# A change to a kernel

A Trainium2 kernel in Tile. Each change is traced through the code before it is run; then its result is given, and at the end why.

## The inputs

From the reference program:

~~~python
D_MODEL = 1024
BATCH = 1
SEQ = 256
DEPTH = 2
GRID_W = 64
CTX_LEN = 256
HEAD_DIM = 64
ATTN_SCALE = HEAD_DIM ** -0.5
CONV_A_CH = D_MODEL // 2
CONV_A_WIDTH = 31
CONV_B_CH = D_MODEL // 2
CONV_B_WIDTH = 3
CONV_SPLITS = [CONV_A_CH, 2 * CONV_A_CH, 2 * CONV_A_CH + CONV_B_CH, 2 * CONV_A_CH + 2 * CONV_B_CH]
CONV_IN_COLS = 2 * CONV_A_CH + 3 * CONV_B_CH
CONV_OUT_ROWS = CONV_A_CH + CONV_B_CH
GQA_Q_HEADS = (D_MODEL // 2) // HEAD_DIM
GQA_KV_HEADS = GQA_Q_HEADS // 4
NA_HEADS = (D_MODEL // 2) // HEAD_DIM
NA_WIN_ROWS = 8
NA_WIN_COLS = 16
Q_BLOCK = 128
ROPE_THETA = 10000.0
ROPE_AXIS_DIM = HEAD_DIM // 2
Q_COLS_C = GQA_Q_HEADS * HEAD_DIM
KV_COLS_C = GQA_KV_HEADS * HEAD_DIM
COLS_D = NA_HEADS * HEAD_DIM
ATTN_SPLITS = [Q_COLS_C, Q_COLS_C + KV_COLS_C, Q_COLS_C + 2 * KV_COLS_C,
               Q_COLS_C + 2 * KV_COLS_C + COLS_D, Q_COLS_C + 2 * KV_COLS_C + 2 * COLS_D]
ATTN_IN_COLS = Q_COLS_C + 2 * KV_COLS_C + 3 * COLS_D
N_GROUPS = 4
DEPTH_2 = 1
def setup_inputs(seed=0):
    out = dict(first_inputs(seed))
    for name, value in second_inputs(seed + 1).items():
        if name != "x":
            out[name + "_2"] = value
    return out
def setup_inputs(seed=0):
    import zlib
    import numpy as np
    out = dict(_drawn_inputs(seed))
    spreads = {}
    factors = {'ctx': 5.836,
     'ada_b': 4.859,
     'conv_a_dw_b': 8.0,
     'conv_a_ln_g': 8.0,
     'conv_a_ln_b': 8.0,
     'q_norm_g': 8.0,
     'k_norm_g': 8.0,
     'na_rel_bias': 8.0,
     'router_b1': 8.0,
     'router_b2': 8.0,
     'b_mod_2': 5.639,
     'norm1_g_2': 6.861,
     'ssm_a_re_2': 64.0,
     'ssm_a_im_2': 64.0,
     'ssm_log_dt_2': 64.0,
     'ssm_b_re_2': 64.0,
     'ssm_b_im_2': 64.0,
     'ssm_c_re_2': 64.0,
     'ssm_c_im_2': 64.0,
     'b_ssm_glu_2': 47.168,
     'kv_norm_g_2': 8.0,
     'idx_k_norm_g_2': 8.0,
     'norm2_g_2': 3.901}
    for name, (base, spread) in spreads.items():
        noise = np.random.default_rng([zlib.crc32(name.encode()), seed]).standard_normal(out[name].shape)
        drawn = base * np.exp(spread * noise) if base else spread * noise
        out[name] = jnp.asarray(drawn.astype(out[name].dtype))
    for name, factor in factors.items():
        out[name] = (out[name] * factor).astype(out[name].dtype)
    return out
~~~

## The kernel

This version passes the check below. Parts that the changes do not touch are left out, as marked.

~~~python
from collections import deque
from contextlib import ExitStack
from itertools import cycle
import numpy as np
import concourse.bass as bass
import concourse.tile as tile
from concourse import mybir
F32 = mybir.dt.float32
F32R = mybir.dt.float32r
I32 = mybir.dt.int32
U32 = mybir.dt.uint32
AF = mybir.ActivationFunctionType
# ... lines 13 to 16 left out
P = 128
# ... lines 18 to 39 left out
def constants():
# ... lines 41 to 67 left out
    attn = {k: parts.pop(k) for k in ("flip8", "wneg")}
    rope = {k: parts.pop(k) for k in ("cos", "sin")}
    late = {k: parts.pop(k) for k in ("causal", "pair", "eye32")}
# ... lines 71 to 79 left out
class Kernel:
    def __init__(self, ctx, tc, I, out, dbg=None):
# ... lines 82 to 94 left out
        self.cols = []
        self.build_stream()
    def build_stream(self):
# ... lines 98 to 121 left out
        def experts(l):
            for e in range(NE):
                if l and e == TABLES + 4:
                    st.append(("space", F32))
                for kind in ("gate", "up", "down"):
# ... lines 127 to 184 left out
    def early_slots(self, l):
        self.es_early = [ExitStack() for _ in range(2)]
# ... lines 187 to 195 left out
    def more_slots(self, pool, l, n):
        self.st_end = self.st_ends[l]
        for _ in range(n):
# ... lines 199 to 225 left out
    def load_expert(self, t, kind, l, i):
        if kind == "gate":
# ... lines 228 to 238 left out
    def w(self, kind):
# ... lines 240 to 242 left out
        return self.st_loaded.pop(i), i
    def done(self, *nums):
        for i in nums:
            slot = self.st_slot.pop(i)
# ... lines 247 to 250 left out
    def push(self, pre, pe):
        self.queue.append((pe, pre() if pre else None))
        while len(self.queue) > LEAD:
            self.pop()
    def pop(self):
        pe, got = self.queue.popleft()
        pe(got)
        self.step()
    def step(self):
        due = [f for n, f in self.deferred if n <= 1]
        self.deferred = [(n - 1, f) for n, f in self.deferred if n > 1]
        for f in due:
            f()
        self.tick()
    def after(self, n, f):
        self.deferred.append((n, f))
    def flush(self):
        while self.queue:
            self.pop()
        while self.deferred:
            self.step()
# ... lines 272 to 275 left out
    def slowly(self, g, first, n):
        for _ in range(first):
            yield
        for _ in g:
            for _ in range(n):
                yield
    def paced(self, g, n, m):
        i = 0
        for _ in g:
            yield
            i += 1
            if i % n == 0:
                for _ in range(m - n):
# ... lines 289 to 292 left out
    def split(self, w):
        return self.split_lo(w, self.split_hi(w))
# ... lines 295 to 307 left out
    def features(self, w, c0, n, xh, xl, T, post, bank=None, num=None, H=None):
        nk = w.shape[1]
        def pe(HL):
            H, L = HL
            for b in range((n + P - 1) // P):
                m = min(P, n - b * P)
                cs = slice(b * P, b * P + m)
                a = (bank or self.acc)()
                for k in range(nk):
                    self.mm(a[0:m, 0:T], H[:, k, cs], xh[:, k, 0:T], k == 0, False)
                    self.mm(a[0:m, 0:T], H[:, k, cs], xl[:, k, 0:T], False, False)
                    self.mm(a[0:m, 0:T], L[:, k, cs], xh[:, k, 0:T], False, k == nk - 1)
                post(c0 // P + b, a)
        ws = w[:, :, c0:c0 + n]
        self.push(lambda: self.split_lo(ws, H) if H is not None else self.split(ws), pe)
        if num is not None:
            self.done(num)
    def tokens(self, w, num, xh, xl, tiles, post, accs=None, first=True, last=True):
        nk, n = w.shape[1], w.shape[2]
        st = accs if accs is not None else {}
        def pe(HL, k):
            H, L = HL
            for t in tiles:
                if t not in st or (accs is None and k == 0):
                    st[t] = self.acc()
                ts = slice(t * P, (t + 1) * P)
                for j in range(2):
                    s, e = first and k + j == 0, last and k + j == nk - 1
                    self.mm(st[t][:, 0:n], xh[:, k + j, ts], H[:, j], s, False)
                    self.mm(st[t][:, 0:n], xl[:, k + j, ts], H[:, j], False, False)
                    self.mm(st[t][:, 0:n], xh[:, k + j, ts], L[:, j], False, e)
                if last and k == nk - 2:
                    post(t, st[t])
        for k in range(0, nk, 2):
            self.push(lambda k=k: self.split(w[:, k:k + 2]), lambda HL, k=k: pe(HL, k))
# ... lines 343 to 350 left out
    def pd(self):
        return self.ps.tile([P, 512], F32, tag="d", bufs=2, name="pd")
# ... lines 353 to 384 left out
        u = pool.tile([P, n], F32, tag=tag + "u", name="ru")
        self.ts(x, v, -0.5 * scale, OP.mult, -0.5 * eps_col, OP.add)
        self.act(u, x, AF.Sqrt, scale=-2.0)
        self.nc.vector.reciprocal(r, u)
        if n == 1:
            self.stt(u, r, x, r, OP.mult, OP.mult)
        else:
            self.tt(u, r, r, OP.mult)
            self.tt(u, u, x, OP.mult)
        self.stt(r, u, 1.5, r, OP.add, OP.mult)
        return r
    def setup(self):
        nc, I, cp = self.nc, self.I, self.cp
        self.tiny = cp.tile([P, 1], F32, name="tiny")
        nc.gpsimd.memset(self.tiny, 1.0)
        self.cc = cp.tile([P, 56], F32, name="cc")
        nc.gpsimd.memset(self.cc, 0.0)
        craw = cp.tile([P, 3, 8], F32, name="craw")
        for i, n in enumerate(("c", "c_ctx", "c_2")):
            a = I[n] if n == "c_ctx" else I[n][0]
            nc.sync.dma_start(craw[:, i], a.rearrange("(p k) -> p k", p=P))
        self.csb = cp.tile([P, CONST.shape[1]], F32, name="csb")
        nc.scalar.dma_start(self.csb, I["const"])
        self.modb = cp.tile([P, 3, 6, 8], F32, name="modb")
        self.modc = cp.tile([P, 3, 6, 8, 2], F32, name="modc")
        self.brow = self.modc.rearrange("p m s k i -> p (m s k i)")[0:16, 96:96 + P]
        nc.scalar.dma_start(self.brow, I["ada_b"][0, 0:2 * D].rearrange("(r c) -> r c", c=P))
        nc.scalar.dma_start(self.modb[:, 0:2].rearrange("p l s k -> p (l s) k")[:, 2:12],
                            I["ada_b"].rearrange("l (s p k) -> p (l s) k", s=6, p=P)[:, 2:12])
        for i, n in enumerate(("x", "ctx")):
            nc.sync.dma_start(self.x[:, 2 * i:2 * i + 2], I[n][0].rearrange("(t p) d -> p t d", p=P))
        self.st_fill()
        self.act(self.cc[:, 0:24].rearrange("p (k i) -> p i k", i=3), craw, AF.Silu)
        rows = self.rowsp = cp.tile([P, P], F32, name="rows")
        self.roff = {}
        o = 0
        for name in ("conv_a_dw_b", "conv_a_ln_g", "conv_a_ln_b", "conv_b_dw_w", "ssm_a_re_2", "ssm_a_im_2",
                     "ssm_d_2", "b_ssm_glu_2"):
            a = I[name][0]
            if len(a.shape) == 2:
                a = a.rearrange("a b -> (a b)")
            n = a.shape[0] // P
            nc.gpsimd.dma_start(rows[o:o + n], a.rearrange("(r c) -> r c", c=P))
            self.roff[name] = (o, n)
            o += n
        self.rows = rows[0:o]
    def setup2(self):
        nc, I, cp = self.nc, self.I, self.cp
        nc.gpsimd.dma_start(self.modb[:, 2], I["b_mod_2"][0].rearrange("(s p k) -> p s k", s=6, p=P))
        self.lncol = cp.tile([P, 4, 2, 8], F32, name="lncol")
        for i, n in enumerate(("ln1_g", "ln1_b", "ln2_g", "ln2_b")):
            nc.gpsimd.dma_start(self.lncol[:, i], I[n].rearrange("l (p k) -> p l k", p=P))
        self.gcol = cp.tile([P, 2, 8], F32, name="gcol")
        nc.gpsimd.dma_start(self.gcol[:, 0], I["norm1_g_2"][0].rearrange("(p k) -> p k", p=P))
        nc.gpsimd.dma_start(self.gcol[:, 1], I["norm2_g_2"][0].rearrange("(p k) -> p k", p=P))
        self.rowt = cp.tile([P, 80], F32, name="rowt")
        self.rb = cp.tile([P, 2], F32, name="rb")
        nc.gpsimd.memset(self.rb, 0.0)
        nc.gpsimd.dma_start(self.rb[0:4], I["router_b1"].rearrange("l n -> n l"))
        nc.gpsimd.dma_start(self.rb[4:36], I["router_b2"].rearrange("l n -> n l"))
        def turn():
            pt = self.pt()
            o = self.rows.shape[0]
            self.tr(pt[:, 0:o], self.rows)
            nc.vector.tensor_copy(self.rowt[:, 0:o], pt[:, 0:o])
        return turn
    def rcol(self, name, i):
        o, n = self.roff[name]
        return self.rowt[:, o + i:o + i + 1]
    def modsec(self, m, s, halves=(0, 1)):
        box = {}
        def pe(w, num, h, k):
            if k == 0:
                box["a"] = self.pd() if not self.held or len(self.held) < 2 else self.acc()
            a = box["a"]
            for j in range(4):
                self.mm(a[32 * j:32 * j + 32], self.cc[:, 3 * (k + j):3 * (k + j) + 32], w[:, k + j], k == 0, k == 4)
            if k == 4:
                self.done(num)
                def end(pool=None, bufs=1):
# ... lines 465 to 471 stand in the diff
            for k in (0, 4):
                yield None, lambda _, w=w, num=num, h=h, k=k: pe(w, num, h, k)
    def mods(self, m, sec):
        for s in sec:
            for p in self.modsec(m, s):
                self.push(*p)
    def hold(self, n):
        self.held = []
        self.fill(n)
    def release(self, pool):
        self.cols = []
        for end in self.held or ():
            end(pool, len(self.held))
        self.held = None
    def turn_cols(self):
        while self.cols:
            self.cols.pop()()
    def next_filler(self):
        while self.fillers:
            p = next(self.fillers[0], None)
            if p:
                return p
            self.fillers.popleft()
    def fill(self, n):
        ready = deque()
        for i in range(n + LEAD):
            p = self.next_filler() if i < n else None
            if p:
                ready.append((p[1], p[0]() if p[0] else None))
            if ready and (i >= LEAD or i >= n):
                pe, got = ready.popleft()
                pe(got)
                self.step()
    def fill_later(self, n):
        for _ in range(n):
            self.push(*self.next_filler())
    def modcol(self, row, m, s, hs):
        pt = self.pt()
        sel = self.c("cond")[:, 2:3] if m == 2 else self.c("cond")[:, 0:2]
        n = sel.shape[1]
        if isinstance(hs, int):
            for k in range(4):
                self.mm(pt[:, k * n:(k + 1) * n], row[:, k * P:(k + 1) * P], sel, True, True)
            ks = slice(4 * hs, 4 * hs + 4)
            b = self.modb[:, m, s, ks].unsqueeze(2).to_broadcast([P, 4, n])
            self.stt(self.modc[:, m, s, ks, 0:n], pt[:, 0:4 * n].rearrange("p (k i) -> p k i", i=n), float(s), b,
                     OP.add, OP.add)
            return
        for k in range(8):
            self.mm(pt[hs, k * n:(k + 1) * n], row.rearrange("m (p k) -> m k p", k=8)[:, k], sel, True, True)
        v = pt[hs, 0:8 * n].rearrange("p (k i) -> p k i", i=n)
        o = self.modc[hs, m, s, :, 0:n]
        b = self.modb[hs, m, s].unsqueeze(2).to_broadcast([64, 8, n])
        if s in (1, 4):
            self.stt(o, v, 1.0, b, OP.add, OP.add)
        else:
            self.tt(o, v, b, OP.add)
    def put(self, col):
        v = self.small.tile([P, 8], F32, tag="rowcol", bufs=5, name="rowcol")
        self.nc.vector.tensor_copy(v, col)
        d = self.dr.tile([P, 8], F32, tag="rowd", bufs=8, name="rowd")
        self.nc.gpsimd.dma_start(d, v)
        return d.rearrange("p k -> (p k)")
    def get(self, pool, d, tag, bufs=1):
        t = pool.tile([P, D], F32, tag=tag, bufs=bufs, name=tag)
        self.nc.gpsimd.dma_start(t, d.partition_broadcast(P))
        return t
    def row(self, pool, col, tag, bufs=1):
        return self.get(pool, self.put(col), tag, bufs)
    def load_bcast(self, pool, ap, tag, n=D):
        t = pool.tile([P, n], F32, tag=tag, name=tag)
        self.nc.gpsimd.dma_start(t, ap.partition_broadcast(P))
        return t
    def norm(self, pool, x, out):
        nc = self.nc
        st = pool.tile([P, 2, 6], F32, tag="bn", bufs=2, name="bn")
        mv = pool.tile([P, 2], F32, tag="mv", bufs=2, name="mv")
        for h in range(2):
            nc.vector.bn_stats(st[:, h], x[:, h * 512:(h + 1) * 512])
        nc.vector.bn_aggr(mv, st)
# ... lines 552 to 554 left out
    def fold(self, pool, l, i, m, s_sc, s_sh, n, tag):
        G = pool.tile([P, 2, 2, 8], F32, tag=tag, bufs=1, name=tag)
        g, b = self.lncol[:, i, l], self.lncol[:, i + 1, l]
        for j in range(n):
            self.tt(G[:, 0, j], g, self.modc[:, m, s_sc, :, j], OP.mult)
            self.tt(G[:, 1, j], b, self.modc[:, m, s_sc, :, j], OP.mult)
            self.tt(G[:, 1, j], G[:, 1, j], self.modc[:, m, s_sh, :, j], OP.add)
        return G
    def transposed(self, x, T, k, nk=8, bank=None):
        pt = (bank or self.pt)()
        for t in range(T):
            self.tr(pt[:, t * P:(t + 1) * P], x[:, t].rearrange("t (p k) -> t k p", k=nk)[:, k])
        return pt
    def affine(self, out, a, G, k, T, o=0, vector=0):
        for j in range((T + 1) // 2):
            cs = slice(j * S, (j + 1) * S)
            g, b = G[:, 0, j, k:k + 1], G[:, 1, j, k:k + 1]
            if (k + j + o) % 2 and not vector or vector == 2:
                self.act(out[:, cs], a[:, cs], AF.Identity, scale=g, bias=b)
            else:
                self.ts(out[:, cs], a[:, cs], g, OP.mult, b, OP.add)
    def prepare(self, pool, src, T, G, xh, xl, also=(), vector=0, k0=0, k1=8):
        v = {}
        for k in range(k0, k1 + 2):
            if k < k1:
                v[k] = pool.tile([P, T * P], F32, tag="v", bufs=3 if T > 2 else 5, name="v")
                self.affine(v[k], src(k), G, k, T, vector=vector)
            if k in also:
                also[k]()
            if k0 < k <= k1:
                self.act(xh[:, k - 1], v[k - 1], AF.Copy)
            if k > k0 + 1:
                self.tt(xl[:, k - 2], v.pop(k - 2), xh[:, k - 2].bitcast(F32), OP.subtract)
    def conv(self):
        nc, I, tc = self.nc, self.I, self.tc
        with ExitStack() as es:
            self.hl = es.enter_context(tc.tile_pool(name="hl", bufs=LEAD + 1))
            pool = es.enter_context(tc.tile_pool(name="conv", bufs=1))
            x = self.x
            ones = pool.tile([P, P], F32, name="ones")
            nc.gpsimd.memset(ones, 1.0 / 512)
            xh = pool.tile([P, 8, 512], F32R, name="xh")
            xl = pool.tile([P, 8, 512], F32R, name="xl")
            ya = pool.tile([P, 4, 512], F32, name="ya")
            tmp = pool.tile([P, 4, 2, S], F32, name="tmp")
            es2 = ExitStack()
            cin = es2.enter_context(tc.tile_pool(name="cin", bufs=1))
            dwr = cin.tile([31, 512], F32, name="dwr")
            nc.gpsimd.dma_start(dwr, I["conv_a_dw_w"][0])
            raw = lambda k: (ya[:, k] if k < 4 else tmp[:, k - 4].rearrange("p s t -> p (s t)"))
            for k in range(8):
                pt = self.pt()
                for t in range(4):
                    self.tr(pt[:, t * P:(t + 1) * P], x[:, t, k * P:(k + 1) * P])
                self.copy(raw(k), pt)
            pt = self.pt()
            self.tr(pt[:, 0:16], self.brow)
            nc.vector.tensor_copy(self.modb[:, 0, 0:2].rearrange("p s k -> p (s k)"), pt[:, 0:16])
            for s in (1, 0):
                for p in self.modsec(0, s, (0,)):
                    self.push(*p)
            turn = self.setup2()
            dw = cin.tile([P, 4, 31], F32, name="dw")
            ypad = cin.tile([P, 4, 2, S + 30], F32, name="ypad")
            bpad = cin.tile([P, 2, 2, S + 2], F32, name="bpad")
            nc.gpsimd.memset(ypad, 0.0)
            nc.gpsimd.memset(bpad, 0.0)
            self.flush()
            G = pool.tile([P, 2, 2, 8], F32, name="G")
            def columns(h):
                ks = slice(4 * h, 4 * h + 4)
                for i in range(2):
                    nc.vector.tensor_copy(G[:, i, :, ks], self.modc[:, 0, 1 - i, ks].rearrange("p k j -> p j k"))
            def section(f):
                w, num = self.w("conv")
                def post(c, a):
                    self.after(2, lambda: f(c, a.rearrange("p (s t) -> p s t", s=2)))
                return lambda c, *bank: self.features(w, c * P, P, xh, xl, 512, post, *bank,
                                                      num=num if c == 3 else None)
            accs = {}
            def half(w, c, h, post=None):
                def pe(HL):
                    H, L = HL
                    if not h:
                        accs[c] = self.acc()
                    for k in range(4):
                        xk = 4 * h + k
                        self.mm(accs[c], H[:, k], xh[:, xk], not xk, False)
                        self.mm(accs[c], H[:, k], xl[:, xk], False, False)
                        self.mm(accs[c], L[:, k], xh[:, xk], False, xk == 7)
# ... lines 645 to 651 stand in the diff
            def taps(c):
                dg = cin.tile([P, TAPS, P], F32, tag="dg", bufs=1, name="dg")
                for j in range(TAPS):
                    self.act(dg[:, j], self.c("ident"), AF.Copy, scale=dw[:, c, j:j + 1])
                def products(_):
                    a = self.pd()
                    for j in range(TAPS):
                        self.mm(view(a.unsqueeze(1), 0), dg[:, j], ypad[:, c, :, j:j + S], j == 0, j == TAPS - 1)
                    def out():
                        self.act(ya[:, c], a, AF.Identity, bias=self.rcol("conv_a_dw_b", c))
                        ready.add(c)
                    self.after(2, out)
                self.push(None, products)
            def dwconv():
                n = 0
                for c in range(4):
                    v = view(ya, c)
                    while c not in ready:
                        yield
                    if c < 2:
                        self.ts(v, ypad[:, c, :, 0:S], dw[:, c, 0:1], OP.mult, self.rcol("conv_a_dw_b", c), OP.add)
                    for j in range(1 if c < 2 else TAPS, 31):
                        self.stt(v, ypad[:, c, :, j:j + S], dw[:, c, j:j + 1], v, OP.mult, OP.add)
                        n += 1
                        if n % 4 == 0:
                            yield
            def yb(c, a):
                self.tt(tmp[:, c], a, tmp[:, c], OP.mult)
            def convb(c, a):
                b = bpad[:, c % 2]
                self.tt(b[:, :, 1:1 + S], a, tmp[:, c], OP.mult)
                self.ts(tmp[:, c], b[:, :, 0:S], self.rcol("conv_b_dw_w", c), OP.mult)
                for j in range(1, 3):
                    self.stt(tmp[:, c], b[:, :, j:j + S], self.rcol("conv_b_dw_w", 4 * j + c), tmp[:, c],
                             OP.mult, OP.add)
            def gate(c, a):
                self.act(tmp[:, c], a, AF.Sigmoid)
            def value(c, a):
                self.tt(ypad[:, c, :, 15:15 + S], a, tmp[:, c], OP.mult)
                if c == 0:
# ... lines 692 to 711 stand in the diff
                else:
                    turn()
                    pt = self.pt()
                    for i in range(4):
                        self.tr(pt[:, i * 32:i * 32 + 31], dwr[:, i * P:(i + 1) * P])
                    nc.vector.tensor_copy(dw, pt[:, 0:P].rearrange("p (c j) -> p c j", c=4)[:, :, 0:31])
            mods = (p for s in (2, 3, 4) for p in self.modsec(0, s))
            for i, f in enumerate((lambda c, a: self.act(tmp[:, c], a, AF.Copy), convb, yb)):
                part = section(f)
                for c in range(4):
                    part(c)
                    self.push(*next(mods))
                    if (i, c) in ATAPS:
                        taps(ATAPS[i, c])
            self.push(None, lambda _: [self.parts(view(xh, 4 + c), view(xl, 4 + c), tmp[:, c]) for c in range(4)])
            self.flush()
            self.drain_bg()
            es2.close()
            mix = es.enter_context(tc.tile_pool(name="mix", bufs=1))
            g1 = [self.row(mix, self.modc[:, 0, 2, :, i], f"g1{i}") for i in range(2)]
            w, num = self.w("convo")
            self.fillers.append(self.modsec(0, 5))
            accs = {}
            m = self.pd()
            for c in range(4):
                self.mm(m, ones, ya[:, c], c == 0, c == 3)
            sq = tmp.rearrange("p c s t -> p c (s t)")
            for c in range(4):
                self.tt(ya[:, c], ya[:, c], m, OP.subtract)
                self.act(sq[:, c], ya[:, c], AF.Square)
            self.fill(1)
            m2 = self.pd()
            for c in range(4):
                self.mm(m2, ones, sq[:, c], c == 0, c == 3)
            self.fill(1)
            self.tokens(w[:, 4:8], None, xh[:, 4:8], xl[:, 4:8], range(4), None, accs, True, False)
            rs = pool.tile([P, 512], F32, tag="v", bufs=3, name="rs")
            self.ts(rs, m2, 1e-5, OP.add)
            self.act(rs, rs, AF.Sqrt)
            nc.vector.reciprocal(rs, rs)
            for c in range(4):
                self.tt(ya[:, c], ya[:, c], rs, OP.mult)
                self.act(ya[:, c], ya[:, c], AF.Silu, scale=self.rcol("conv_a_ln_g", c),
                         bias=self.rcol("conv_a_ln_b", c))
            for c in range(4):
                self.parts(xh[:, c], xl[:, c], ya[:, c])
            while self.queue:
                self.pop()
            self.folded(0)
            post = self.mixed(mix, x, 4, 0, g1, lambda: mix.tile([P, 512], F32, tag="mo", bufs=2, name="mo"))
            self.tokens(w[:, 0:4], num, xh, xl, range(4), post(0), accs, False, True)
            w, num = self.w("convo")
            self.tokens(w, num, xh, xl, range(4), post(1))
            while self.queue:
                self.pop()
            self.fillers.append(self.modsec(1, 0))
            self.hold(4)
            self.flush()
    def mixed(self, pool, x, T, l, g1, place):
        st = pool.tile([P, T, 2, 6], F32, name="bn")
        mv = pool.tile([P, T, 2], F32, name="mv")
        def half(h):
            def post(t, a):
                cs = slice(h * 512, (h + 1) * 512)
                if h + t == 1:
                    self.warm(AF.Sqrt)
                u = place()
                self.tt(u, a, g1[t // 2][:, cs], OP.mult)
                if l == 0:
                    self.stt(x[:, t, cs], x[:, t, cs], ALPHA, u, OP.mult, OP.add)
                else:
                    self.tt(x[:, t, cs], x[:, t, cs], u, OP.add)
                self.nc.vector.bn_stats(st[:, t, h], x[:, t, cs])
                if h == 1:
                    self.nc.vector.bn_aggr(mv[:, t], st[:, t])
                    if t == T - 1:
                        self.normed(pool, mv, T, lambda t: x[:, t])
            return post
        return half
    def normed(self, pool, mv, T, src):
# ... lines 792 to 801 left out
    def mixer_out(self, yh, yl, x, T, l, kind):
        with self.tc.tile_pool(name="mix", bufs=1) as pool:
# ... lines 804 to 810 left out
            self.flush()
# ... lines 812 to 820 left out
    def moe(self, l, T):
# ... lines 822 to 826 left out
        with ExitStack() as es:
# ... lines 828 to 844 left out
            with ExitStack() as es2:
                if MORE[l][1]:
                    self.more_slots(es2.enter_context(tc.tile_pool(name="ring3", bufs=1)), l, MORE[l][1])
                ep = es2.enter_context(tc.tile_pool(name="exp", bufs=1))
                self.experts(ep, mp, l, T, hhl, rt)
            with ExitStack() as es2:
                ep = es2.enter_context(tc.tile_pool(name="over", bufs=1))
# ... lines 852 to 872 left out
    def combine(self, cp, T, early):
# ... lines 874 to 880 left out
        v = [[self.acc() for _ in range(2)] for t in range(T)]
# ... lines 882 to 934 left out
    def route(self, rp, mp, l, T, x, hhl, rt):
# ... lines 936 to 939 left out
        G = self.hG
# ... lines 941 to 951 left out
        for k in range(8):
# ... lines 953 to 960 left out
            for i in (k,) if T > 2 else (k - 1, k) if k % 2 else ():
                self.affine(hT[:, i], banks[i], G, i, T, vector=HV[l][i])
# ... lines 963 to 990 left out
        for _ in range(2):
            self.tt(*los.pop(0), OP.subtract)
# ... lines 993 to 1030 left out
        before = rp.tile([P, T, NE], F32, name="before")
# ... lines 1032 to 1036 left out
        a = self.pd()
# ... lines 1038 to 1040 left out
        for _ in range(2):
            self.tt(*los.pop(0), OP.subtract)
# ... lines 1043 to 1075 left out
    def order(self, ep, l, T, rt):
# ... lines 1077 to 1084 left out
        big, ib, q, u, r, s = (part(n) for _ in range(6))
# ... lines 1086 to 1115 left out
        oh, tm = (part(T2 * NE).rearrange("p (t n) -> p t n", t=T2) for _ in range(2))
# ... lines 1117 to 1127 left out
        eq, tm = (part(T2 * NB).rearrange("p (t n) -> p t n", t=T2) for _ in range(2))
# ... lines 1129 to 1154 left out
    def experts(self, ep, mp, l, T, hhl, rt):
# ... lines 1156 to 1168 left out
        def dispatch(xs, k, n, late=True):
            OH = self.OH
            pd = self.pd()
            m = n * SLOTS
            for j in range(2):
                for i in range(2):
                    for t in range(T):
                        self.mm(pd[:, j * 256:j * 256 + m], hhl[:, t, i, k + j], OH[:, t, 0:m], i + t == 0,
                                i == 1 and t == T - 1)
            f = lambda: self.copy(xs[:, k:k + 2, 0:m], pd.rearrange("p (j s) -> p j s", j=2)[:, :, 0:m])
            self.after(2, f) if late else f()
        def hidden(e, xs):
            _, first, last = seq[e]
            if not first:
                st["w"] = self.w("gate"), self.w("up")
            (wg, ng), (wu, nu) = st["w"]
            js = slice(e % 4 * SLOTS, (e % 4 + 1) * SLOTS)
            def pe(k):
                if k == 0:
                    st["a"] = self.acc()
                a = st["a"]
                for j in (k, k + 1):
                    self.mm(a[lo], xs[:, j, js], wg[:, j], j == 0, j == 7)
                    self.mm(a[hi], xs[:, j, js], wu[:, j], j == 0, j == 7)
                if k == 6:
                    if last:
                        self.done(ng, nu)
                    self.act(g[hi], a[lo], AF.Silu)
                    self.stt(g[hi], a[hi], st["gs", e // 4][hi, e % 4:e % 4 + 1], g[hi], OP.mult, OP.mult)
            return [(None, lambda _, k=k: pe(k)) for k in range(0, 8, 2)]
        def down(e):
            _, first, last = seq[e]
# ... lines 1201 to 1204 left out
            def turn(_):
# ... lines 1206 to 1211 left out
            def pe(k):
                if k == 0:
                    st["y"] = self.acc()
                a, hT = st["y"], st["hT"]
                for i in (k, k + 1):
                    self.mm(a[lo], hT[:, i], w[:, i, 0:512], i == 0, i == 3)
                    self.mm(a[hi], hT[:, i], w[:, i, 512:1024], i == 0, i == 3)
                if k == 2:
                    if last:
                        self.done(num)
                    out(a)
# ... lines 1223 to 1228 left out
            return (None, turn), [(None, lambda _, k=k: pe(k)) for k in (0, 2)]
        def gates(q):
            n = self.count(l, q)
            src, j0 = rt["gB" if q else "gA"], 4 * q
            pd = self.pd()
            gs = st["gs", q] = ep.tile([P, 4], F32, tag="gs", bufs=2, name="gs")
            for j in range(n):
                for t in range(T):
                    self.mm(pd[hi, j:j + 1], self.OH[:, t, j * SLOTS:(j + 1) * SLOTS].bitcast(F32),
                            src[:, t, j0 + j:j0 + j + 1], t == 0, t == T - 1)
            nc.vector.tensor_copy(gs[hi, 0:n], pd[hi, 0:n])
# ... lines 1240 to 1248 left out
        def spread(p):
            m, nk = slots(p), 4 // T
            def pe(u):
                OT, y = st["OT", p][0:m], st["ysb"][0:m].rearrange("s i (p k) -> s i k p", k=8)
                a = self.pd()
                for k in range(nk):
                    for i in range(2):
                        self.mm(a[:, k * T * P:(k + 1) * T * P], y[:, i, nk * u + k], OT, i == 0, i == 1)
                def add():
                    for k in range(2):
                        kk, i = (nk * u + k, 0) if T == 2 else (u, k)
                        r = self.res[:, kk, i * S:(i + 1) * S]
                        self.stt(r, a[:, k * S:(k + 1) * S], self.modc[:, l, 5, kk:kk + 1, i], r, OP.mult, OP.add)
                self.after(2, add)
            return [(None, lambda _, u=u: pe(u)) for u in range(8 // nk)]
        def job(f, *a):
            self.push(None, lambda _: f(*a))
# ... lines 1266 to 1273 left out
        for e in range(NB):
# ... lines 1275 to 1284 left out
            for i, p in enumerate(hidden(e, now)):
                self.push(*p)
                if i == 1 and turn:
                    self.push(*turn)
# ... lines 1289 to 1292 left out
                for _ in range(T // 2):
                    if adds:
                        self.push(*adds.pop(0))
            for p in rest:
                self.push(*p)
# ... lines 1298 to 1307 left out
        for p in adds:
            self.push(*p)
        self.flush()
        self.fillers.extend(self.modsec(2, s) for s in (0, 1, 5)) if l else \
            self.fillers.extend(self.modsec(1, s) for s in range(1, 6))
        self.fill(2)
        self.push(*turn)
        for p in rest:
            self.push(*p)
        while self.queue:
            self.pop()
        self.fill(2)
        self.flush()
        for p in spread(npair - 1):
            self.push(*p)
        self.flush()
        self.drain_bg()
    def overflow(self, ep, l, T, rv, hhl, rt):
# ... lines 1326 to 1344 left out
        with tc.For_i(0, rv, 1):
            oh, _ = self.pick(ep, l, T, rt, e, rows, px)
# ... lines 1347 to 1349 left out
            for k in range(8):
                pd = self.pd()
                for i in range(2):
                    for t in range(T):
                        self.mm(pd[:, 0:64], hhl[:, t, i, k], OH[:, t], i + t == 0, i == 1 and t == T - 1)
                self.copy(xs[:, k], pd[:, 0:64])
            full = slice(0, 512)
            self.act(sg, prod(xs, self.gather_expert(w, "gate", rows), 8, full), AF.Silu)
# ... lines 1358 to 1378 left out
    def attn(self):
        nc, I, tc = self.nc, self.I, self.tc
        x = self.x
        with ExitStack() as es:
# ... lines 1383 to 1417 left out
            self.flush()
# ... lines 1419 to 1421 left out
    def attn_in(self, pool, x, qT, kT, vc, qdT, kdT, vd, residual):
# ... lines 1423 to 1427 left out
        xh = pool.tile([P, 8, 512], F32R, name="xh")
        xl = pool.tile([P, 8, 512], F32R, name="xl")
        G = self.fold(pool, 0, 2, 1, 1, 0, 2, "G")
        wk, wq = self.w("attn"), self.w("attn")
        self.prepare(pool, lambda k: self.transposed(x, 4, k), 4, G, xh, xl,
# ... lines 1433 to 1502 left out
        self.tokens(*wk, xh, xl, range(4), post_kv)
        self.tokens(*wq, xh, xl, range(2), post_q)
        for T, dst in ((512, kdT), (None, None), (S, qdT)):
# ... lines 1506 to 1508 left out
            if T is None:
                self.tokens(w, num, xh, xl, range(4), lambda t, a: self.copy(vd[:, t], a))
# ... lines 1511 to 1513 left out
            for c in range(4):
                self.features(w, c * P, P, xh, xl, T, post, None, num if c == 3 else None)
        self.flush()
        self.drain_bg()
    def heads(self, hp, x, qT, kT, vc, qdT, kdT, vd, oh, ol):
# ... lines 1519 to 1534 left out
        def unit(c, t):
# ... lines 1536 to 1545 left out
            def scores():
                ss = box["s"] = [self.acc() for _ in range(2)]
# ... lines 1548 to 1578 left out
            def values():
                pv = self.pd()
# ... lines 1581 to 1593 left out
    def early(self, kind, x, post, bank, got):
        w, num = self.w(kind)
        got += [w, num]
# ... lines 1597 to 1601 left out
    def rms_mod(self, pool, h, ss, uh, ul, gi, s_sc, s_sh, early):
        G = pool.tile([P, 2, 1, 8], F32, tag="rmG", name="rmG")
        self.tt(G[:, 0, 0], self.gcol[:, gi], self.modc[:, 2, s_sc, :, 0], OP.mult)
        self.nc.vector.tensor_copy(G[:, 1, 0], self.modc[:, 2, s_sh, :, 0])
# ... lines 1606 to 1614 left out
        self.prepare(pool, lambda k: self.transposed(hn, 2, k, 8, self.acc if k % 2 else None), 2, G, uh, ul,
                     {0: lambda: next(early), 5: release})
    def second(self):
        nc, I, tc = self.nc, self.I, self.tc
        h = self.x[:, 2:4]
        with ExitStack() as es:
# ... lines 1621 to 1624 left out
            with ExitStack() as es2:
# ... lines 1626 to 1640 left out
                def blocks(kind, xh, xl, n, f):
                    for hh in range(2):
# ... lines 1643 to 1645 left out
                        for c0 in range(0, 512, n):
                            self.features(w, c0, n, xh, xl, S, post, None, num if c0 + n == 512 else None)
# ... lines 1648 to 1664 left out
                while self.queue:
                    self.pop()
# ... lines 1667 to 1680 left out
                while len(self.queue) > 1:
                    self.pop()
                win, hvs, ux = [], [], []
                early = self.early("ffg", ux, lambda c, a: self.act(hvs[0][:, c], a[:, 0:S], AF.Silu), self.pd, win)
                self.warm(AF.Sqrt)
                next(early)
                self.flush()
                self.done(n5)
        self.dump("h1", h)
        with ExitStack() as es:
# ... lines 1691 to 1698 left out
            self.push(None, lambda _: self.turn_cols())
# ... lines 1700 to 1707 left out
            def down(wd, num, hh_, hl_, k, first, last):
                box = []
                def pe(HL, halves):
                    for t in range(2):
                        for hh, (H, L) in zip(halves, HL):
                            a = accs[t, hh]
                            ts = slice(t * P, (t + 1) * P)
                            for j in range(2):
                                self.mm(a, hh_[:, k + j, ts], H[:, j], first and j == 0, False)
                                self.mm(a, hl_[:, k + j, ts], H[:, j], False, False)
                                self.mm(a, hh_[:, k + j, ts], L[:, j], False, last and j == 1)
                            if last:
                                finish(t, hh)
# ... lines 1721 to 1725 left out
                self.push(lambda: self.split(wd[:, k:k + 2, 0:512]), pe0)
                self.push(lambda: self.split(wd[:, k:k + 2, 512:1024]),
# ... lines 1728 to 1731 left out
            for i in range(6):
# ... lines 1733 to 1743 left out
                for c in range(n if i else 0):
                    self.features(wg, c * P, P, uh, ul, S, post_g, self.pd, ng if c == n - 1 else None)
# ... lines 1746 to 1749 left out
                for c in range(n):
                    self.features(wu, c * P, P, uh, ul, S, post_u, self.pd, nu if c == n - 1 else None)
                if i == 5:
                    self.push(None, lambda _: self.warm(AF.Sqrt))
# ... lines 1754 to 1761 left out
            self.flush()
# ... lines 1763 to 1772 left out
    def ssm_tables(self, place):
# ... lines 1774 to 1778 left out
        other = self.st_pools[self.st_early].tile([P, 4096], F32, tag=f"w{self.st_early}", name="w")
        BT = self.BT = other.rearrange("p (j i m) -> p j i m", j=N, i=2)
# ... lines 1781 to 1783 left out
        cr = other[:, 0:1024].rearrange("p (i k u s) -> p i k u s", i=2, k=4, u=2)
        bre, bim, t1, t2 = (other[:, 1024 + i * 256:1280 + i * 256].rearrange("p (j c) -> p j c", j=N)
                            for i in range(4))
        bt = other[:, 2048:2560].rearrange("p (j n) -> p j n", j=N)
# ... lines 1788 to 1795 left out
        dt, th, lr, li, lm, a, b, cre, cim, den = (part(N) for _ in range(10))
        cs = part(2 * N).rearrange("p (i j) -> p i j", i=2)
        c0, s0 = cs[:, 0], cs[:, 1]
        oa, _ = self.roff["ssm_a_re_2"]
        ob, _ = self.roff["ssm_a_im_2"]
# ... lines 1801 to 1836 left out
        for _ in range(2):
# ... lines 1838 to 2021 left out
    def middle(self, mp, sp, w, num, uh, ul, yh, yl, at):
# ... lines 2023 to 2033 left out
        (space2, num2), (space3, num3) = (self.w("space") for _ in range(2))
# ... lines 2035 to 2055 left out
        def post_kv(t, a):
# ... lines 2057 to 2059 left out
            if t == 1:
                self.after(2, norms)
        def norms():
# ... lines 2063 to 2069 left out
            self.after(2, turn)
# ... lines 2071 to 2078 left out
        def attended():
            while scan[0] in self.bg:
                next(scan[0], self) is self and self.bg.remove(scan[0])
            got.extend(sp.tile([P, 4, S], F32R, tag=f"at{i}", name="at") for i in range(2))
            return got
        got = []
# ... lines 2085 to 2101 left out
        mods = (p for q in (2, 3) for p in self.modsec(2, q))
        for dst in (ga, gb):
            for hh in range(2):
                for _ in range(2):
                    self.push(*next(mods))
# ... lines 2107 to 2112 left out
        while self.queue:
            self.pop()
        while scan[0] in self.bg or not got:
            self.tick()
        self.done(self.ct_num)
        return ga, gb, (num2, num3), *got
# ... lines 2119 to 2200 left out
    def run(self):
        nc, I, tc = self.nc, self.I, self.tc
        self.ext = {}
        self.small = self.ctx.enter_context(tc.tile_pool(name="small", bufs=1))
        self.x = self.small.tile([P, 4, D], F32, name="x")
        self.setup()
        self.conv()
        self.dump("x1", self.x)
        self.moe(0, 4)
        self.dump("x2", self.x)
        self.attn()
        self.dump("x3", self.x[:, 0:2])
        self.moe(1, 2)
        self.es_early[1].close()
        self.hl = self.ctx.enter_context(tc.tile_pool(name="hl", bufs=LEAD + 1))
        self.second()
# ... lines 2217 to 2225 left out
def body(nc, tc, I, out, dbg=None):
    with ExitStack() as ctx:
        ctx.enter_context(tc.manual_schedule())
        Kernel(ctx, tc, I, out, dbg).run()
# ... lines 2230 to 2243 left out
~~~

## The check

Each version is built for the chip and then run in the instruction-level simulator with its race detector on. The run must end, and the outputs must be finite and agree with the reference within bounds. A version can fail by a data race, a semaphore race, a deadlock, NaN or inf, wrong values, a read of memory that it has not written, or a refusal by the build. The simulator fills memory that was never written with NaN and refuses most reads of bytes that still belong to an earlier tile. Tile gives a tile its slot at its first write; tiles of one tag take their slots in the order in which the code first writes them, while other ready work may be reordered; a deadlock over slots is found when the kernel is built.

## Change 1, to the kernel above

~~~diff
--- before.py
+++ after.py
@@ -465,7 +465,7 @@
                     row = (pool or self.small).tile([P, 512], F32, tag="modrow", bufs=bufs, name="modrow")
                     self.act(row, a, AF.Copy)
                     col = lambda: self.modcol(row, m, s, slice(64 * h, 64 * h + 64) if m or s > 1 else h)
-                    self.cols.append(col) if pool else self.after(2, col)
+                    self.cols.append(col) if pool else self.after(2 if m or s > 1 or h else 1, col)
                 self.held.append(end) if self.held is not None else end()
         for h in halves:
             w, num = self.w("mod")
@@ -645,7 +645,7 @@
                     if h:
                         a = accs.pop(c)
                         self.after(2, lambda: post(c, a.rearrange("p (s t) -> p s t", s=2)))
-                self.push(lambda: self.split(w[:, 4 * h:4 * h + 4, c * P:(c + 1) * P]), pe)
+                return lambda: self.split(w[:, 4 * h:4 * h + 4, c * P:(c + 1) * P]), pe
             def view(t, c):
                 return t[:, c].rearrange("p (s t) -> p s t", s=2)
             ready = {0, 1}
@@ -692,20 +692,30 @@
                     self.bg.append(dwconv())
             w0, num0 = self.w("conv")
             columns(0)
-            self.prepare(pool, raw, 4, G, xh, xl, {1: lambda: half(w0, 0, 0), 3: lambda: half(w0, 1, 0)}, 0, 0, 4)
-            other = [p for s in (1, 0) for p in self.modsec(0, s, (1,))]
-            for p in other:
-                self.push(*p)
-            half(w0, 2, 0)
-            half(w0, 3, 0)
-            self.flush()
-            columns(1)
+            jobs = [half(w0, c, 0) for c in range(4)]
+            splits = {}
+            def split(c):
+                splits[c] = jobs[c][0]()
+            def run(pe, got=None):
+                pe(got)
+                self.step()
+            self.prepare(pool, raw, 4, G, xh, xl, {1: lambda: split(0)}, 0, 0, 4)
+            for c in range(4):
+                if c < 3:
+                    split(c + 1)
+                run(jobs[c][1], splits.pop(c))
+                if c == 0:
+                    for s in (1, 0):
+                        for _, pe in self.modsec(0, s, (1,)):
+                            run(pe)
+                if c == 1:
+                    columns(1)
             second = section(value)
-            self.prepare(pool, raw, 4, G, xh, xl, {5: lambda: half(w0, 0, 1, gate), 7: lambda: second(0, self.pd)},
-                         0, 4, 8)
+            self.prepare(pool, raw, 4, G, xh, xl, {5: lambda: self.push(*half(w0, 0, 1, gate)), 7: lambda: second(0, self.pd)},
+                         1, 4, 8)
             for c in range(4):
                 if c:
-                    half(w0, c, 1, gate)
+                    self.push(*half(w0, c, 1, gate))
                     if c == 3:
                         self.done(num0)
                     second(c)
~~~

### Trace

1. Hunks in order.
   - `modsec.end`: the defer count of `modcol` becomes 1 for m=0, s<=1, h=0. It touches the `modrow` tile (bufs=1), a `pt` bank and `modc[:, 0, s, 0:4]`.
   - `half`: returns `(pre, pe)` instead of pushing it.
   - Main hunk: first-half jobs are run directly, with splits one ahead in pool `hl`. The h=1 modulation jobs go after job 0 and `columns(1)` after job 1. Both `push` of `other` and a `flush` go.
   - Second `prepare`: argument `vector` 0 becomes 1. Second-half `half` calls are wrapped in `self.push(*...)`.

2. Defer count 1. `pop` runs `pe(got)` then `self.step()`, and `step` takes `n <= 1` as due. So `end()` writes `row` with `self.act(row, a, AF.Copy)`, and `modcol` follows in the same step. Does it read anything not yet written? `row` is written one instruction earlier on ScalarE, and the matmul reading it is a tracked dependency. `modb[:, 0, 0:2]` is filled by the `tensor_copy` from `pt` before the first push, and `cond` comes from the constants already loaded. The column write goes to `modc` elements 0..95 of each partition, while `brow` aliases 96..223, so no overlap exists.

3. `modrow` has one slot in this path. First group: s=1, k=4 writes the row and its column job reads it at once; s=0, k=4 then writes the next. The old row's last reader is emitted before the new row's first write, so no cycle over the slot.

4. `return lambda: self.split(...), pe` parses as a tuple, since a lambda body ends at the comma. Are all callers changed? Calls are `jobs = [half(w0, c, 0) ...]`, the one at key 5, and the one in the c loop; the last two are unpacked into `push`. `c`, `h`, `w` are parameters, so no late binding of the comprehension variable.

5. Emission by hand. `split(0)` occurs at k=1 of the first `prepare`.
   - c=0: `split(1)`, then job 0, step. Then s=1: k=0, step; k=4 writes row and defers (2), step leaves 1. s=0: k=0, step runs the s=1 column job; k=4 writes the new row, defers (2), step leaves 1.
   - c=1: `split(2)`, job 1, step runs the s=0 column job. Then `columns(1)`.
   - c=2: `split(3)`, job 2. c=3: job 3.
   The question was whether `columns(1)` could read `modc[:, 0, 0, 4:8]` too early. The step inside `run` for job 1 emits that write first, so it does not. The same walk shows the s=1 row being read before the s=0 row takes the single slot.

6. Operands of job 0. `prepare` with k0=0, k1=4 loops k=0..5: `xh[:, k-1]` for k=1..4 gives 0..3, `xl[:, k-2]` for k=2..5 gives 0..3. Job c reads `xk` 0..3. All are emitted before the first `run`.

7. Pool `hl`, bufs `LEAD + 1`. At most two splits are live: c and c+1. The value of LEAD is in left-out lines, but the former code pushed a job at k=1 and another at k=3 while `xh[:, 3]` was still unwritten, and it passed, so LEAD is at least 2. Three slots suffice. The queue was emptied by the `flush` before `G`, so no older split is waiting.

8. Generator use. `for _, pe in self.modsec(0, s, (1,))` yields `(None, lambda _, w=w, ...)`, and `run(pe)` passes `None`. `self.w("mod")` is now called for s=0 after the s=1 tile's `done(num)`. Request order is conv, mod, mod, conv as before, since `section(value)` still comes after. The bodies of `w` and `done` are mostly left out. What is printed shows weights released earlier relative to requests, never later.

9. PSUM. Jobs take four `acc` tiles over time, one per c, as before. Each modulation uses `self.pd()` (bufs=2), with `held` unset. Its k=0 and k=4 matmuls are adjacent, with start at k=0 only, in quadrants 32j. No other group enters that bank between them, so no start flag clears another group's bits. The 4*2 moving columns of `modcol` go to a `pt` tile of its own. `accs` groups remain open across `pd` and `pt` work, but in other banks, since two live tiles do not share one.

10. Removed `flush`. Queue is empty, as everything went through `run`. Are deferred items left? First-half jobs add none; the two column jobs ran in step 5. So second `prepare` starts with an empty queue and empty deferred list.

11. Second `prepare`. `raw(4..7)` is `tmp`, and `gate` writes `tmp[:, c]`. Could a gate run before raw(7) is read? Key 5 pushes one job, key 7 a second; with LEAD at least 2 neither push pops. raw(7) is read by `affine` at k=7, ahead of `also[7]`. xh[7] is written at k=8 and xl[7] at k=9, before further pushes. The gate comes later.

12. `vector=1`: the test `(k + j + o) % 2 and not vector or vector == 2` is false, so all go to `self.ts` with `g`, `b` as two fp32 `[P, 1]` scalars and SBUF fp32 input. The Trainium skill requires pointer scalars of one instruction to share a dtype; both are F32 slices of `G`. Every operand starts at partition 0. The arithmetic differs from ScalarE at most by a rounding. The `v` slots (3) hold k, k-1, k-2 as before.

13. `columns(1)` writes `G[..., 4:8]`. First-half affines read only columns 0..3, and the second half's affines come after it in program order. Cross-engine read-after-write through `modc` (VectorE writes, VectorE copies) is same-engine; the Trainium skill warns that queue order alone leaves this stale, and Tile's tracked dependency through `modc` supplies the wait.

14. Weighing. No fault was met on any printed line. The riskiest new access is `columns(1)` reading s=0's upper half of `modc`, closed by `self.step()` inside `run` of job 1, with the single `modrow` slot next, closed by the step after s=0, k=0. Remaining doubt lies in the left-out `w`, `done`, `tick` and in router sensitivity to a last-bit change. The forecast is that the version passes.

Verdict before the run: it passes the check (chance of passing: 91 in 100).

### Result

The version passed the check.

## Why change 1 passed

A near version read memory that it had not written, or went out of bounds:

~~~text
RuntimeError: Attempt to read data for sbuf tensor xl_117 (id: 21) accessed memory that's uninitialized
~~~

From that version to this one:

~~~diff
--- before.py
+++ after.py
@@ -466,5 +466,5 @@
                     self.act(row, a, AF.Copy)
                     col = lambda: self.modcol(row, m, s, slice(64 * h, 64 * h + 64) if m or s > 1 else h)
-                    self.cols.append(col) if pool else self.after(2 if m or s > 1 else 1, col)
+                    self.cols.append(col) if pool else self.after(2 if m or s > 1 or h else 1, col)
                 self.held.append(end) if self.held is not None else end()
         for h in halves:
@@ -646,5 +646,5 @@
                         a = accs.pop(c)
                         self.after(2, lambda: post(c, a.rearrange("p (s t) -> p s t", s=2)))
-                self.push(lambda: self.split(w[:, 4 * h:4 * h + 4, c * P:(c + 1) * P]), pe)
+                return lambda: self.split(w[:, 4 * h:4 * h + 4, c * P:(c + 1) * P]), pe
             def view(t, c):
                 return t[:, c].rearrange("p (s t) -> p s t", s=2)
@@ -693,20 +693,28 @@
             w0, num0 = self.w("conv")
             columns(0)
-            others = [p for s in (1, 0) for p in self.modsec(0, s, (1,))]
-            def other(n):
-                for _ in range(n):
-                    self.push(*others.pop(0))
-            self.prepare(pool, raw, 4, G, xh, xl, {1: lambda: half(w0, 0, 0), 3: lambda: other(2), 5: lambda: half(w0, 1, 0)}, 0, 0, 4)
-            other(2)
-            half(w0, 2, 0)
-            half(w0, 3, 0)
-            self.flush()
-            columns(1)
+            jobs = [half(w0, c, 0) for c in range(4)]
+            splits = {}
+            def split(c):
+                splits[c] = jobs[c][0]()
+            def run(pe, got=None):
+                pe(got)
+                self.step()
+            self.prepare(pool, raw, 4, G, xh, xl, {1: lambda: split(0)}, 0, 0, 4)
+            for c in range(4):
+                if c < 3:
+                    split(c + 1)
+                run(jobs[c][1], splits.pop(c))
+                if c == 0:
+                    for s in (1, 0):
+                        for _, pe in self.modsec(0, s, (1,)):
+                            run(pe)
+                if c == 1:
+                    columns(1)
             second = section(value)
-            self.prepare(pool, raw, 4, G, xh, xl, {5: lambda: half(w0, 0, 1, gate), 7: lambda: second(0, self.pd)},
-                         0, 4, 8)
+            self.prepare(pool, raw, 4, G, xh, xl, {5: lambda: self.push(*half(w0, 0, 1, gate)), 7: lambda: second(0, self.pd)},
+                         1, 4, 8)
             for c in range(4):
                 if c:
-                    half(w0, c, 1, gate)
+                    self.push(*half(w0, c, 1, gate))
                     if c == 3:
                         self.done(num0)
~~~

The riskiest place is the moment job 0 is issued. Its matmuls read `xh[:, xk]` and `xl[:, xk]` for xk 0 to 3. In `prepare(…, 0, 4)`, `xl[:, k - 2]` is written at k=2 to 5, and each write stands after the `also[k]()` call of the same trip. Here the only hook is `{1: lambda: split(0)}`, which merely splits weights; every `run(jobs[c][1], …)` stands after `prepare` returns, so `xl` 0 to 3 are already written.

The near version pushed one job at k=1, two at k=3 and one at k=5, and `push` pops once the queue exceeds LEAD. The parent pushed two jobs before `xh[:, 3]` was written and passed, so LEAD is at least 2. The near failure fits LEAD 2 or 3. With 3, the fourth push pops job 0 at k=5, before `xl[:, 3]` is written. With 2, the third push pops it at k=3, before `xl[:, 1]`. Either way the first unwritten operand is in `xl`, as `xl_117` says. Which trip it was is likely only, since LEAD's value is left out.

The deciding rule, taken from the code: a hook must not pop a job whose operands the same trip or later trips still write.

The other ordering, `columns(1)` after the last `modcol`, is kept by the `self.step()` in job 1's `run`.

On a chip. No chip run of this version is shown, and a pass in the simulator leaves that open.

The trace in hindsight. The forecast was right. Step 6 decided it: `xh` 0 to 3 and `xl` 0 to 3 are all emitted before the first `run`. Step 5's countdown recounts correctly: the s=1 column job runs after s=0, k=0, and the s=0 one after job 1. Step 11 checks the same hazard in the second `prepare`, where two pushes pop nothing. One detail of step 9 is false: for s=0 the k=0 and k=4 matmuls are not adjacent, since the `self.step()` after k=0 runs the s=1 `modcol`, as step 5 says. Its matmuls go to a `pt` tile in another bank, so step 9's conclusion holds.

Step 14 ranks `columns(1)` as riskiest, while the near run broke at the access that step 6 closed. Step 7's bound on LEAD rests on the earlier pass; step 8 rested on the left-out bodies of `w` and `done`. The pass settles those doubts and the rounding doubt for this build and these inputs.

To carry over. When jobs are pushed from hooks inside a producing loop, count the pushes against the queue depth and check whether a pop there reads a slice that the loop writes only later, in the same trip or a following one.
